# A change to a kernel

A Trainium2 kernel in raw Bass for eight cores. Each change is traced through the code before it is run; then its result is given, and at the end why.

## The inputs

From the reference program:

~~~python
D_MODEL = 1024
BATCH = 8
SEQ = 2048
DEPTH = 1
DEC_BATCH = 128
DEC_SEQ = 8
PAST_LEN = 2048
PAGE_SIZE = 128
HEAD_DIM = 64
H_FOX = 8
H_DIFF = 4
V_DIFF = 2 * HEAD_DIM
W_FOX = H_FOX * HEAD_DIM
W_DIFF_QK = H_DIFF * 2 * HEAD_DIM
W_DIFF_V = H_DIFF * V_DIFF
D_FF = -(-8 * D_MODEL // (3 * 256)) * 256
Q_BLOCK = 128
ALPHA = (2 * DEPTH) ** 0.25
BETA = (8 * DEPTH) ** -0.25
LN_EPS = 1e-5
NEG_INF = -1e30
FORGET_BIAS_INIT = 3.0
COL_SPLITS = (W_FOX, W_FOX, W_FOX, H_FOX, W_DIFF_QK, W_DIFF_QK, W_DIFF_V, D_MODEL, D_MODEL)
D_IN = sum(COL_SPLITS)
def setup_inputs(seed: int = 0) -> dict:
    key = jax.random.key(seed)
    ks = jax.random.split(key, 40)
    n_pages = PAST_LEN // PAGE_SIZE
    n_used = DEC_BATCH * n_pages
    n_phys = (5 * n_used) // 4
    def nrm(k, shape, scale=1.0):
        return jax.random.normal(k, shape, jnp.float32) * scale
    page_table = jax.random.permutation(ks[0], n_phys)[:n_used].reshape(DEC_BATCH, n_pages).astype(jnp.int32)
    return {
        "x_prompt": nrm(ks[1], (BATCH, SEQ, D_MODEL)),
        "x_sample": nrm(ks[2], (DEC_BATCH, DEC_SEQ, D_MODEL)),
        "c_prompt": nrm(ks[3], (BATCH, D_MODEL)),
        "c_sample": nrm(ks[4], (DEC_BATCH, D_MODEL)),
        "cache_k_fox": nrm(ks[5], (DEPTH, n_phys, PAGE_SIZE, H_FOX, HEAD_DIM)),
        "cache_v_fox": nrm(ks[6], (DEPTH, n_phys, PAGE_SIZE, H_FOX, HEAD_DIM)),
        "cache_logf_fox": jax.nn.log_sigmoid(FORGET_BIAS_INIT + nrm(ks[7], (DEPTH, n_phys, PAGE_SIZE, H_FOX))),
        "cache_k_diff": nrm(ks[8], (DEPTH, n_phys, PAGE_SIZE, H_DIFF, 2, HEAD_DIM)),
        "cache_v_diff": nrm(ks[9], (DEPTH, n_phys, PAGE_SIZE, H_DIFF, V_DIFF)),
        "page_table": page_table,
        "w_ada": nrm(ks[10], (DEPTH, D_MODEL, 6 * D_MODEL), 0.5 * D_MODEL ** -0.5),
        "b_ada": nrm(ks[11], (DEPTH, 6 * D_MODEL), 0.01),
        "w_in": nrm(ks[12], (DEPTH, D_MODEL, D_IN), D_MODEL ** -0.5),
        "b_forget": FORGET_BIAS_INIT + nrm(ks[13], (DEPTH, H_FOX), 0.1),
        "lambda_q1": nrm(ks[14], (DEPTH, HEAD_DIM), 0.1),
        "lambda_k1": nrm(ks[15], (DEPTH, HEAD_DIM), 0.1),
        "lambda_q2": nrm(ks[16], (DEPTH, HEAD_DIM), 0.1),
        "lambda_k2": nrm(ks[17], (DEPTH, HEAD_DIM), 0.1),
        "subln_gain": 1.0 + nrm(ks[18], (DEPTH, V_DIFF), 0.02),
        "w_branch_a": nrm(ks[19], (DEPTH, W_FOX, D_MODEL), BETA * W_FOX ** -0.5),
        "w_branch_b": nrm(ks[20], (DEPTH, W_DIFF_V, D_MODEL), BETA * W_DIFF_V ** -0.5),
        "w_out": nrm(ks[21], (DEPTH, D_MODEL, D_MODEL), BETA * D_MODEL ** -0.5),
        "ln1_gain": 1.0 + nrm(ks[22], (DEPTH, D_MODEL), 0.02),
        "ln1_bias": nrm(ks[23], (DEPTH, D_MODEL), 0.02),
        "w_ffn_gate": nrm(ks[24], (DEPTH, D_MODEL, D_FF), BETA * D_MODEL ** -0.5),
        "w_ffn_up": nrm(ks[25], (DEPTH, D_MODEL, D_FF), BETA * D_MODEL ** -0.5),
        "w_ffn_down": nrm(ks[26], (DEPTH, D_FF, D_MODEL), BETA * D_FF ** -0.5),
        "ln2_gain": 1.0 + nrm(ks[27], (DEPTH, D_MODEL), 0.02),
        "ln2_bias": nrm(ks[28], (DEPTH, D_MODEL), 0.02),
    }
~~~

## The kernel

This version passes the check below. Parts that the changes do not touch are left out, as marked.

~~~python
from contextlib import ExitStack
import numpy as np
import concourse.bass as bass
import concourse.mybir as mybir
from concourse.bass_utils import run_bass_kernel_spmd
F32 = mybir.dt.float32
BF16 = mybir.dt.bfloat16
I32 = mybir.dt.int32
AF = mybir.ActivationFunctionType
ALU = mybir.AluOpType
AX = mybir.AxisListType
NCORES = 8
D = 1024
KC = 8
T = 2048
DFF = 2816
FC = 22
DIN = 5128
NR = 17
# ... lines 20 to 24 left out
SH1, SC1 = 0, 8
G1, SH2, SC2, G2 = 0, 1024, 2048, 3072
NW, NP = 5, 7
LAG = 3
NPT = 4
# ... lines 30 to 48 stand in the diff
        t += dt
        done += w * dt
# ... lines 51 to 54 left out
    for ph, i, dt, w in LENGTHS:
        e = share[(ph, i)]
        while n < 128 and e >= t0 + (t1 - t0) * n / 127:
            at.setdefault((ph, i), []).append(ITEMS[n])
# ... lines 59 to 65 stand in the diff
        self.sem = nc.alloc_semaphore(name)
        self.n = 0
        self.at = {}
        self.last = None
    def up(self, *event, by=1):
        self.n += by
        self.at[event] = self.n
        self.last = event
        return self.sem, by
    def alias(self, *event):
        self.at[event] = self.n
# ... lines 77 to 86 left out
    def wait_ge(self, count, *event):
        value = count.at[event]
        if value > self.passed.get(count, 0):
            self.passed[count] = value
            self.eng.wait_ge(count.sem, value)
# ... lines 92 to 107 left out
        self.scalar_tensor_tensor, self.reciprocal, self.reduce_sum = eng.scalar_tensor_tensor, eng.reciprocal, eng.reduce_sum
# ... lines 109 to 113 left out
def build_program(n_phys):
# ... lines 115 to 130 left out
    w_fg = din("w_fg", [D, DFF]); w_fu = din("w_fu", [D, DFF]); w_fd = din("w_fd", [DFF, D])
# ... lines 132 to 137 left out
    mod = nc.dram_tensor("mod", [NR, 4 * D], F32, kind="Internal").ap()
    zkeep = nc.dram_tensor("zkeep", [T, D], F32, kind="Internal").ap()
# ... lines 140 to 164 stand in the diff
            te = e + 1e-3 * (k + 1)
# ... lines 166 to 172 left out
    ORDER = []
    for n, (use, free, x) in enumerate(WUSE):
        ORDER.append((max(use - WLEAD, WUSE[n - NW][1] if n >= NW else -1e6), 0, x))
    for n, (use, x) in enumerate(PUSE):
        ORDER.append((max(use - PLEAD, ss_at[(n - NP) // 4] if n >= NP else -1e6), 1, ("keys", n)))
# ... lines 178 to 190 stand in the diff
    pslot = lambda n: n % NP
    STAGE = {}
    for ph in (P1F, P1D):
        for nm, b in ph:
# ... lines 195 to 202 left out
            if nm[0] == "V":
                for t in [] if s else range(16):
                    STAGE[(base, t)] = len(STAGE)
                if s or ph is P1F:
# ... lines 207 to 213 stand in the diff
    es = ExitStack()
    with es:
# ... lines 216 to 221 left out
        modT = sb("modT", [128, 16, NR]); badaT = sb("badaT", [128, 16])
# ... lines 223 to 234 left out
        r3 = sb("r3", [128, 8 * 2176], BF16)
        r4 = sb("r4", [128, 8192], BF16)
        rp = sb("rp", [128, NP * 2048 + 2048 + 4096 + 2048 + 1024 + 2048], BF16)
        rv = sb("rv", [128, 3072], BF16)
        oS = sb("oS", [128, 1024])
        wr = [sb(f"wr{i}", [128, 2048], BF16) for i in range(NW)]
        psall = es.enter_context(nc.psum_tensor("ps", [128, 4096], F32))
        psum = [psall[:, i * 512:(i + 1) * 512] for i in range(8)]
        r1f, r3f, r4f = (r[:, :].bitcast(F32) for r in (r1, r3, r4))
        QT = r1[:, 0:16384].rearrange("p (k t) -> p k t", t=T)
        oTs = r1[:, 16384:17408].rearrange("p (k t) -> p k t", t=128)
# ... lines 246 to 257 left out
        KT = r2[:, 0:8192].rearrange("p (k t) -> p k t", t=T)
# ... lines 259 to 261 left out
        def aT(f):
            if f < 8:
                return r2[:, f * 2048:(f + 1) * 2048]
            if f < 11:
# ... lines 266 to 279 stand in the diff
        stage = [r4f[:, 2048 + i * 512:2560 + i * 512] for i in range(4)]
        xsn = r4f[:, 2048:3072].rearrange("p (k t) -> p k t", t=128); xst = r4f[:, 3072:4096].rearrange("p (k t) -> p k t", t=128)
        PT = [r4[:, i * 1024:(i + 1) * 1024].rearrange("p (x q) -> p x q", q=512) for i in range(NPT)]
# ... lines 283 to 289 left out
        sg = [r4f[:, 3072 + i * 512:3584 + i * 512] for i in range(2)]
# ... lines 291 to 294 left out
        QBD = rp[:, o:o + 2048].rearrange("p (k s c) -> p k s c", s=16, c=16); o += 2048
        biasAll = rp[:, o:o + 4096].bitcast(F32).rearrange("p (h b g) -> p h b g", b=16, g=16); o += 4096
        PTnew = rp[:, o:o + 2048].rearrange("p (b c) -> p b c", c=128); mTs = rp[:, o:o + 1024].rearrange("p (k t) -> p k t", t=128); o += 2048
        PTs = [rp[:, o + i * 512:o + i * 512 + 512].rearrange("p (j c) -> p j c", c=128) for i in range(2)]; o += 1024
        tmpS = [rp[:, o + i * 1024:o + (i + 1) * 1024].bitcast(F32) for i in range(2)]
        oAs = rp[:, o:o + 1024]; sqs = rp[:, o + 1024:o + 2048].bitcast(F32)
        gts = rp[:, 0:4096].bitcast(F32).rearrange("p (f t) -> p f t", t=128)
        abs_ = [rp[:, 4096 + i * 2048:6144 + i * 2048].rearrange("p (k n) -> p k n", n=256) for i in range(4)]
# ... lines 303 to 308 stand in the diff
        osel = rv[0:16, 1024:2048].bitcast(F32); Vs = rv[:, 2048:3072]
        aTs = rv[:, 0:FC * 128].rearrange("p (f t) -> p f t", t=128)
        zs = oS[:, :]
        accS, pgsum = ident_f, tri_f
        filled = Count(nc, "psum_filled")
        by_act = Count(nc, "written_by_act"); by_dve = Count(nc, "written_by_dve"); by_pool = Count(nc, "written_by_pool")
# ... lines 315 to 320 stand in the diff
        st_out = [Count(nc, f"stage_stored{i}") for i in range(4)]; lf_out = Count(nc, "logf_stored")
        ba_got = [Count(nc, f"bada_in_slot{i}") for i in range(2)]; mod_out = [Count(nc, f"mod_stored{i}") for i in range(2)]
        o_got = Count(nc, "sample_o_moved"); g_out = [Count(nc, f"gate_stored{i}") for i in range(4)]; g_back = Count(nc, "gates_back")
        xt_got = [Count(nc, f"x_in_slot{i}") for i in range(4)]; z_out = [Count(nc, f"z_stored{i}") for i in range(4)]
# ... lines 325 to 331 stand in the diff
        def ps(*key):
            return psum[bank.get(key, 3)]
        def even(i):
            return i % 2 == 0
        RINGS = {"g": (0, 2, 3, 4, 5, 6, 7), "s": (4, 5, 6, 7), "o": (0, 2, 3)}
        def pe_program(pe):
            held, turn, ring_now = {}, {"g": 0, "s": 0, "o": 0}, ["g"]
            def fill(ring, freed, *key):
                b = RINGS[ring][turn[ring] % len(RINGS[ring])]
                turn[ring] += 1
                if b in held:
                    pe.wait_ge(held[b][0], *held[b][1])
                held[b] = (freed, key)
                bank[key] = b
                return psum[b]
# ... lines 347 to 357 left out
            def w512(*x):
                return weights(*x)[:, :].rearrange("p (k n) -> p k n", n=512)
            def accumulate(out, pairs):
                for i, (l, r) in enumerate(pairs):
                    ins = pe.matmul(out, lhsT=l, rhs=r, start=(i == 0), stop=(i == len(pairs) - 1))
                return ins
            def done(*x):
                filled.alias("done", *x)
# ... lines 366 to 403 left out
            def tail(n):
# ... lines 405 to 410 left out
                if 2 <= n < 6:
# ... lines 412 to 415 left out
                    for q in range(2):
                        for br in range(2):
                            c0 = (2 * q + br) * 128
                            ins = accumulate(p_[:, c0:c0 + 128], [(w[:, 4 * br + k, q * 128:(q + 1) * 128], oTs[:, 4 * br + k, :]) for k in range(4)])
                    ins.then_inc(*filled.up("br", S, n - 2))
# ... lines 421 to 427 stand in the diff
                    back(S)
            def items(ph, i):
                for n in AT.get((ph, i), ()):
                    if n < 128 and even(n):
                        score(n // 2)
                    elif n < 128:
                        values(n // 2)
                    elif n == 128:
                        select(15)
                    else:
# ... lines 438 to 444 stand in the diff
                    ins = accumulate(p_[:, i * NR:(i + 1) * NR], [(w[:, k, q * 128:(q + 1) * 128], cT[:, k, :]) for k in range(KC)])
                ins.then_inc(*filled.up("ada", b))
                done("ada", b)
            filled.alias("modT")
            def project(ph, i):
                nm, b = (P1F if ph == "1f" else P1D)[i]
                base, sample, prompt = nm[0:2], ph == "1f", nm[-1] != "s"
                if nm[0] != "V":
                    w = w256(nm, b)
# ... lines 454 to 468 stand in the diff
                    for t in (list(range(16)) if prompt else []) + ([S] if sample else []):
# ... lines 470 to 512 left out
            def attend(X):
                nm = "AB"[X]
                V = Vf if X == 0 else Vd
# ... lines 516 to 525 left out
                for i in range(len(PAIRS) + LAG):
# ... lines 527 to 561 left out
                    ins.then_inc(*filled.up("v", X, i))
                    if kb == last:
# ... lines 564 to 571 stand in the diff
                ring_now[0] = "g"
            def rows(b):
                w = w256("ada", b)
                p_ = single(by_dve, "rows", b)
                accumulate(p_[0:NR, 0:256], [(cT[:, k, :], w[:, k, :]) for k in range(KC)]).then_inc(*filled.up("rows", b))
                done("ada", b)
# ... lines 578 to 607 left out
            def outproj(t):
                for h in range(2):
# ... lines 610 to 614 left out
                    if t == 15:
                        done("WO", 2 * h)
# ... lines 617 to 641 stand in the diff
# ... lines 642 to 659 left out
        def act_program(act):
# ... lines 661 to 669 left out
            def items(ph, i):
                for n in AT.get((ph, i), ()):
                    u = n // 2
                    if n < 128 and even(n):
                        act.wait_ge(by_dve, "sadd", u)
                        if u >= 2:
                            act.wait_ge(filled, "pv", u - 2)
                            act.wait_ge(by_dve, "psum", u - 2)
                        act.activation(out=PTs[u % 2], in_=tmpS[u % 2].rearrange("p (j c) -> p j c", c=128), func=AF.Exp).then_inc(*by_act.up("sexp", u))
                    elif (n < 128 and u % 4 == 0 and u) or n == 128:
                        b = u // 4 - 1
                        act.wait_ge(filled, "sel", b)
                        if b:
                            act.wait_ge(o_got, b - 1)
                        act.copy(out=osel, in_=ps("sel", b)[0:16, :]).then_inc(*by_act.up("sel", b))
                    elif n == 130:
                        act.wait_ge(filled, "oTs")
                        act.copy(out=oTs, in_=ps("oTs")[:, :].bitcast(BF16).rearrange("p (k t) -> p k t", t=128)).then_inc(*by_act.up("oTs"))
                    elif n == 136:
                        normal(S, zs)
                    elif n == 137:
                        features(S)
# ... lines 692 to 701 left out
            def features(t):
                act.wait_ge(filled, "h2T", t)
                out = oTs if t == S else QT[:, :, t * 128:(t + 1) * 128]
                act.copy(out=out, in_=ps("h2T", t)[:, :].bitcast(BF16).rearrange("p (k t) -> p k t", t=128)).then_inc(*by_act.up("h2T", t))
# ... lines 706 to 711 stand in the diff
# ... lines 712 to 743 left out
                                     in_=ps("bias", hf, q)[:, :].rearrange("p (q b g) -> p q b g", b=8, g=16)).then_inc(*by_act.up("bias", hf, q))
# ... lines 745 to 748 left out
            def attend(X):
                for i in range(len(PAIRS) + LAG):
                    if i < len(PAIRS):
# ... lines 752 to 760 left out
                        else:
                            b = bank.get(("e", X, i, 0), 4)
                            act.activation(out=PT[i % NPT][:, :, j0 * 128:512],
                                           in_=psall[:, b * 512:(b + 2) * 512].rearrange("p (x q) -> p x q", q=512)[:, :, 0:(4 - j0) * 128], func=AF.Exp,
                                           bias=biasD[:, c, kb, p:p + 1], scale=1.0).then_inc(*by_act.up("e", X, i, 1))
                            by_act.alias("e", X, i, 0)
# ... lines 767 to 774 stand in the diff
                        turned(X, c - 1)
                if X:
# ... lines 777 to 788 left out
            def branch(i):
                p, c = i // 4, i % 4
                for f in (2 * p, 2 * p + 1):
# ... lines 792 to 797 left out
                    if c == 3:
                        for br in range(2):
# ... lines 800 to 803 left out
# ... lines 804 to 825 stand in the diff
                items("1f", i)
# ... lines 827 to 846 left out
        def dve_program(dve):
            def own():
                dve.wait_ge(by_dve, *by_dve.last)
            v3 = lambda ap: ap.rearrange("p (s q) -> p s q", q=8)
            hq = lambda ap: ap.rearrange("p j (h q) -> p j h q", q=8)
            def items(ph, i):
                for n in AT.get((ph, i), ()):
                    u = n // 2
                    b, pg = u // 4, u % 4
# ... lines 856 to 861 stand in the diff
                            dve.wait_ge(by_act, "bias", 1, 1)
                        if u >= 2:
                            dve.wait_ge(by_act, "sexp", u - 2)
                        dve.tensor_tensor(out=hq(tv[:, :, 0:64]), in0=hq(sv[:, :, 0:64]),
                                          in1=biasAll[:, :, b, pg * 4:pg * 4 + 4].rearrange("p h g -> p g h").unsqueeze(3).to_broadcast([128, 4, 8, 8]), op=ALU.add)
                        dve.tensor_tensor(out=hq(tv[:, :, 64:128]), in0=hq(sv[:, :, 64:128]),
# ... lines 868 to 891 stand in the diff
                dve.reciprocal(out=small[:, 40:41], in_=ps("rl", b)[:, 0:1]).then_inc(*by_dve.up("rl", b))
# ... lines 893 to 982 left out
            def affine(t, z, tmp, out, G, B_):
# ... lines 984 to 993 stand in the diff
# ... lines 994 to 1090 left out
            def attend(X):
# ... lines 1092 to 1143 left out
                for i in range(len(PAIRS) + LAG):
# ... lines 1145 to 1156 left out
                    if kb == 4 * c + 3:
                        dve.wait_ge(filled, "o", X, c, p)
                        own()
                        if X == 0:
                            finish_fox(c, p)
                            if p == 3:
                                by_dve.alias("oAB", X, c)
# ... lines 1164 to 1171 stand in the diff
# ... lines 1172 to 1181 left out
            def rows(b):
                dve.wait_ge(filled, "rows", b)
                dve.wait_ge(ba_got[b % 2], b)
                if b >= 10:
                    dve.wait_ge(mod_out[b % 2], b - 2)
                dve.tensor_tensor(out=mrow[b % 2], in0=ps("rows", b)[0:NR, 0:256], in1=badab[b % 2], op=ALU.add).then_inc(*by_dve.up("rows", b))
            def branch(i):
                p, c = i // 4, i % 4
                for f in (2 * p, 2 * p + 1):
# ... lines 1191 to 1199 left out
                    dve.tensor_tensor(out=mT[:, f, c * 512:(c + 1) * 512], in0=gtmp[0], in1=gtmp[1], op=ALU.add).then_inc(*by_dve.up("m", f, c))
            def gate_up(f):
# ... lines 1202 to 1215 stand in the diff
                dve.wait_ge(zt_got[n % 4], t)
# ... lines 1217 to 1228 left out
            def down():
# ... lines 1230 to 1232 left out
                for t in ZTILES:
                    if t == S:
                        dve.wait_ge(bcf_got, "g2s")
# ... lines 1236 to 1241 stand in the diff
            dve.wait_ge(by_pool, "tri")
# ... lines 1243 to 1257 left out
            dve.wait_ge(by_act, "lam_exp")
# ... lines 1259 to 1271 stand in the diff
            dve.tensor_tensor(out=four(xst), in0=four(xsn), in1=row(SC1), op=ALU.mult).then_inc(*by_dve.up("hTs0"))
# ... lines 1273 to 1326 left out
        def pool_program(pool):
# ... lines 1328 to 1356 left out
            def rows(w, r0, nr, c0, ncols):
                return w[r0:r0 + nr, c0:c0 + ncols].rearrange("(k p) n -> p k n", p=128)
            def gather(out, table, index):
                return pool.indirect_dma_start(out=out, out_offset=None, in_=table, in_offset=bass.IndirectOffsetOnAxis(ap=index, axis=0))
            for x in ORDER:
# ... lines 1362 to 1374 left out
                if x[0] == "ABs":
                    if x[1] == 0:
                        pool.wait_ge(filled, "pv", 63)
# ... lines 1378 to 1383 stand in the diff
                        pool.wait_ge(filled, "h2T", S)
                    pool.dma_start(out=wd[:, f:f + 2, :], in_=rows(w_fd, f * 128, 256, 0, D)).then_inc(*wd_got.up("all", by=16))
# ... lines 1386 to 1416 left out
        def sp_program(sp):
# ... lines 1418 to 1421 left out
            def items(ph, i):
                for n in AT.get((ph, i), ()):
                    u = n // 2
                    if (n < 128 and n % 2 and u % 4 == 0 and u) or n == 128:
                        b = u // 4 - 1
                        sp.wait_ge(by_act, "sel", b)
                        sp.dma_start(out=oS[8 * b:8 * b + 8, 0:512], in_=osel[0:8, :]).then_inc(*o_got.up(b, 0, by=16))
                        sp.dma_start(out=oS[8 * b:8 * b + 8, 512:1024], in_=osel[8:16, :]).then_inc(*o_got.up(b, by=16))
                    if n == 129:
                        sp.wait_ge(filled, "pv", 63)
                        for x in range(12, 16):
                            sp.wait_ge(g_out[x % 4], x)
                        sp.dma_start(out=gts, in_=gkeep.rearrange("f p t -> p f t")).then_inc(*g_back.up("all", by=16))
                    if n == 134:
                        sp.wait_ge(filled, "br", S, 3)
                        for dst, src in ((sc2s, by_token(SC2)), (Gs, every_row(ln1g)), (Bs, every_row(ln1b)), (g1s, by_token(G1)), (sh2s, by_token(SH2))):
                            sp.dma_start(out=dst, in_=src).then_inc(*bcs_got.up("sc2", by=16))
                    if n == 130:
                        sp.wait_ge(by_dve, "oAs")
                        sp.dma_start(out=zs, in_=xs_in).then_inc(*xs2_got.up("xs", by=16))
# ... lines 1442 to 1449 left out
            sp.dma_start(out=badaT[:, :], in_=b_adaT).then_inc(*consts.up("all", by=16))
            for c in range(4):
# ... lines 1452 to 1458 stand in the diff
                        sp.wait_ge(by_act if even(k) else by_dve, "hT", (i - NX) // 8, k)
# ... lines 1460 to 1491 left out
            for i, (c, p, kb) in enumerate(PAIRS):
                if kb == 4 * c + 3:
                    b = 8 + 4 * c + p
                    if b < 23:
# ... lines 1496 to 1507 stand in the diff
                    for f in (i // 4 * 2, i // 4 * 2 + 1):
# ... lines 1509 to 1527 left out
            for t in range(16):
                sp.wait_ge(by_act, "zn", t)
                sp.dma_start(out=zkeep[t * 128:(t + 1) * 128, :], in_=xt[t % 4]).then_inc(*z_out[t % 4].up(t, by=16))
# ... lines 1531 to 1536 stand in the diff
            sp.dma_start(out=g2b, in_=every_row(mod[0:1, G2:G2 + D])).then_inc(*bcf_got.up("g2", by=16))
            def load_z(n):
                t = ZTILES[n]
                if n >= 4:
# ... lines 1541 to 1547 stand in the diff
# ... lines 1548 to 1615 left out
    return tuple(np.ascontiguousarray(o.astype(np.float32)) for o in outs)
~~~

## The check

Each version is built for the chip and then run in the instruction-level simulator with its race detector on. The run must end, and the outputs must be finite and agree with the reference within bounds. A version can fail by a data race, a semaphore race, a deadlock, NaN or inf, wrong values, a read of memory that it has not written, or a refusal by the build. The simulator fills memory that was never written with NaN and refuses most reads of bytes that still belong to an earlier tile.

## Change 1, to the kernel above

~~~diff
--- before.py
+++ after.py
@@ -30,19 +30,20 @@
 NX = 16
 S = "S"
 PAIRS = [(c, p, kb) for c in range(4) for p in range(4) for kb in range(4 * c + 4)]
-STEP = {i: n for n, i in enumerate(i for i, (c, p, kb) in enumerate(PAIRS) if kb % 4 == 2)}
+STEP = ({i: n for n, i in enumerate(i for i, (c, p, kb) in enumerate(PAIRS) if kb % 4 == 2)},
+        {i: n for n, i in enumerate(i for i, (c, p, kb) in enumerate(PAIRS) if kb == 4 * c + 3)})
 P1F = [("QA", 0), ("QA", 1), ("QBs", 0), ("QBs", 1), ("KBs", 0), ("KBs", 1), ("VBs", 0), ("KA", 0), ("KA", 1), ("VA", 0)]
 P1D = [("QB", 0), ("QB", 1), ("KB", 0), ("KB", 1), ("VB", 0)]
 LENGTHS = ([("1f", i, {"Q": 16, "K": 16, "V": 20}[n[0]] if n[-1] != "s" else 2, 0.6) for i, (n, _) in enumerate(P1F)]
-           + [("2f", i, 5.5, 0.8) for i in range(40)]
+           + [("2f", i, 5.5, 0.65) for i in range(40)]
            + [("1d", i, 15, 0.6) for i in range(5)]
-           + [("2d", i, 5, 1.0) for i in range(40)]
+           + [("2d", i, 5 * (i // 4 + 1), 1.0) for i in range(16)]
            + [("3", i, 14, 0.9) for i in range(16)]
            + [("4", i, 10, 0.5) for i in range(16)]
-           + [("F", i, 16, 0) for i in range(22)])
-FIRST_ITEM, LAST_ITEM = ("1f", 7), ("4", 5)
+           + [("F", i, 4, 0.75) for i in range(88)])
+FIRST_ITEM, LAST_ITEM = ("1f", 7), ("F", 39)
 ITEMS = [0] + [n for u in range(1, 64) for n in (2 * u, 2 * u - 1)] + [127]
-LATE = {6: [128], 7: [129], 8: [130], 9: [131, 132], 10: [133, 134], 12: [135, 136], 14: [137]}
+LATE = {40: [128], 42: [129], 44: [130], 45: [131, 132], 46: [133, 134], 50: [135, 136], 53: [137]}
 def make_plan():
     t, done, at, ends, share = 0.0, 0.0, {}, {}, {}
     for ph, i, dt, w in LENGTHS:
@@ -59,7 +60,7 @@
             n += 1
     assert n == 128
     for i in LATE:
-        at[("4", i)] = LATE[i]
+        at[("F", i)] = LATE[i]
     return at, ends
 class Count:
     def __init__(self, nc, name):
@@ -140,25 +141,26 @@
     gkeep = nc.dram_tensor("gkeep", [16, 128, 128], F32, kind="Internal").ap()
     AT, ENDS = make_plan()
     WLEAD, PLEAD = 50.0, 26.0
+    ADA = (4, 0, 5, 1, 6, 2, 7, 3)
     TURN = (3, 5)
     def blocks_of(ph, i):
         if ph == "1f" or ph == "1d":
             nm, b = (P1F if ph == "1f" else P1D)[i]
             return [(nm, 0), (nm, 1)] if nm[0] == "V" else [(nm, b)]
         if ph == "2f":
-            return [("ada", 8 + 4 * c + p) for n, (c, p, kb) in enumerate(PAIRS) if STEP.get(n) == i and kb == 4 * c + 2]
+            return [("ada", 8 + 4 * c + p) for n, (c, p, kb) in enumerate(PAIRS) if STEP[0].get(n) == i and kb == 4 * c + 2]
         if ph == "3":
             return [("GA", i // 4), ("GB", i // 4), ("AB", i // 4)] if i % 4 == 0 else []
         if ph == "4":
             return [("WO", n) for n in range(4)] if i == 0 else []
         if ph == "F":
-            return [("FG", i // 2), ("FU", i // 2)] if i % 2 == 0 else []
+            return [("FG", i // 8), ("FU", i // 8)] if i % 8 == 0 else []
         return []
-    WUSE = [(-100.0 + n, -99.0 + n, ("ada", b)) for n, b in enumerate((4, 5, 6, 7, 0, 1, 2, 3))]
+    WUSE = [(-100.0 + n, -99.0 + n, ("ada", b)) for n, b in enumerate(ADA)]
     PUSE, pv_at, ss_at = [], {}, {}
     for ph, i, dt, _ in LENGTHS:
         e = ENDS[(ph, i)]
-        held = dt * (4 if ph == "3" else 16 if ph == "4" else 2 if ph == "F" else 1)
+        held = dt * (4 if ph == "3" else 16 if ph == "4" else 8 if ph == "F" else 1)
         if ph != "2f":
             WUSE += [(e - dt, e - dt + held, x) for x in blocks_of(ph, i)]
         for k, n in enumerate(AT.get((ph, i), ())):
@@ -178,13 +180,15 @@
         ORDER.append((max(pv_at[n // 4] - PLEAD, pv_at[(n - NP) // 4] if n >= NP else -1e6), 1, ("vals", n)))
     for x in range(4):
         ORDER.append((pv_at[63] + 1, 2, ("ABs", x)))
+        ORDER.append((pv_at[63] + 2, 2, ("WOs", x)))
     for x in range(11):
-        ORDER.append((ENDS[("F", x + 2)], 2, ("WD", x)))
+        ORDER.append((ENDS[("F", 56 + 2 * x)], 2, ("WD", x)))
+        ORDER.append((ENDS[("F", 87)] + 1 + x, 2, ("late", x)))
     ORDER.sort(key=lambda o: o[0])
     ORDER = [o[2] for o in ORDER]
     WPLACE = {}
     for x in ORDER:
-        if x[0] not in ("keys", "vals", "ABs", "WD"):
+        if x[0] not in ("keys", "vals", "ABs", "WOs", "WD", "late"):
             WPLACE[x] = len(WPLACE)
     WLIST = list(WPLACE)
     wslot = lambda *x: WPLACE[x] % NW
@@ -207,7 +211,7 @@
                     STAGE[(base, S)] = len(STAGE)
     STAGED = list(STAGE)
     GATED = [(f, c) for p in range(4) for c in range(4) for f in (2 * p, 2 * p + 1)]
-    SWILIST = [(f, c) for f in range(FC) for c in (0, 1, 2, 3, S)]
+    SWILIST = [(f, c) for f in range(FC) for c in range(4)]
     SWIGLU = {x: n for n, x in enumerate(SWILIST)}
     ZTILES = list(range(16)) + [S]
     ZTURN = {t: n for n, t in enumerate(ZTILES)}
@@ -266,14 +270,14 @@
                 return r4[:, (f - 8) * 2048:(f - 7) * 2048]
             if f < 19:
                 return r3[:, (f - 11) * 2048:(f - 10) * 2048]
-            late = [wslot("FG", 10), wslot("FU", 10)]
             gone = [wslot("FG", 9), wslot("FU", 9)]
-            spare = [i for i in range(NW) if i not in late + gone]
+            spare = [i for i in range(NW) if i not in lslot + gone]
             return wr[(spare + gone)[f - 19]][:, :]
         hT = r3[:, 0:16384].rearrange("p (k t) -> p k t", t=T)
         hTs = r3[:, 16384:17408].rearrange("p (k t) -> p k t", t=128)
         xt = [r3f[:, i * 1024:(i + 1) * 1024] for i in range(4)]
         g1b, Gb, Bb, sc2b = (r3f[:, 4096 + i * 1024:5120 + i * 1024] for i in range(4))
+        lslot = [wslot("FG", 10), wslot("FU", 10)]
         Agb, Abb, g2n, b2n = (r1f[:, i * 1024:(i + 1) * 1024] for i in range(4))
         zt = [r1f[:, 4096 + i * 1024:5120 + i * 1024] for i in range(4)]
         xin = [r2[:, :].bitcast(F32)[:, i * 512:(i + 1) * 512] for i in range(NX)]
@@ -303,6 +307,8 @@
         g1s, Gs, Bs, sc2s, sh2s = (rp[:, 4096 + i * 2048:6144 + i * 2048].bitcast(F32) for i in range(5))
         h2bs = rp[:, 14336:15360]; ltmps = [rp[:, 16384 + i * 1024:17408 + i * 1024].bitcast(F32) for i in range(2)]
         htmps = rp[:, 18432:20480].bitcast(F32)
+        wos = [r3[:, 8192 + i * 2048:10240 + i * 2048].rearrange("p (k n) -> p k n", n=512) for i in range(4)]
+        sgl = [rp[:, 24576 + i * 512:25088 + i * 512].bitcast(F32).rearrange("p (f t) -> p f t", t=128) for i in range(2)]
         wd = rp[:, 0:FC * 1024].rearrange("p (f d) -> p f d", d=1024)
         g2b = rp[:, FC * 1024:FC * 1024 + 2048].bitcast(F32)
         om = rv[:, 0:1024].bitcast(F32); KsT = rv[:, 0:1024].rearrange("p (k t) -> p k t", t=128)
@@ -315,6 +321,7 @@
         w_got = [Count(nc, f"weights_in_slot{i}") for i in range(NW)]
         k_got = [Count(nc, f"keys_in_slot{i}") for i in range(NP)]; v_got = [Count(nc, f"values_in_slot{i}") for i in range(NP)]
         wd_got = Count(nc, "down_weights_landed"); ab_got = Count(nc, "sample_branch_weights_landed")
+        wos_got = Count(nc, "sample_out_weights_landed"); late_got = Count(nc, "sample_ffn_weights_landed")
         consts = Count(nc, "constants_landed"); conds = Count(nc, "conditions_landed"); ptabs = Count(nc, "page_table_landed")
         wfa_got = Count(nc, "wfa_landed"); lg_got = Count(nc, "past_logf_landed")
         x_got = [Count(nc, f"xT_in_slot{i}") for i in range(NX)]; xs_got = Count(nc, "xsT_landed")
@@ -325,7 +332,7 @@
         bc_got = Count(nc, "rows_landed"); bc2_got = Count(nc, "rows_landed_late"); bcs_got = Count(nc, "sample_rows_landed")
         bcf_got = Count(nc, "ffn_rows_landed"); zt_got = [Count(nc, f"z_in_slot{i}") for i in range(4)]
         y_out = [Count(nc, f"y_stored{i}") for i in range(4)]; ys_out = Count(nc, "ys_stored"); xs2_got = Count(nc, "xs_landed")
-        every = [filled, by_act, by_dve, by_pool, *w_got, *k_got, *v_got, wd_got, ab_got, consts, conds, ptabs, wfa_got, lg_got, *x_got, xs_got, *st_out,
+        every = [filled, by_act, by_dve, by_pool, *w_got, *k_got, *v_got, wd_got, ab_got, wos_got, late_got, consts, conds, ptabs, wfa_got, lg_got, *x_got, xs_got, *st_out,
                  lf_out, *ba_got, *mod_out, o_got, *g_out, g_back, *xt_got, *z_out, bc_got, bc2_got, bcs_got, bcf_got, *zt_got, *y_out,
                  ys_out, xs2_got]
         bank = {}
@@ -421,7 +428,8 @@
                 if n in (6, 7):
                     h = n - 6
                     pe.wait_ge(by_dve, "mTs", 3)
-                    ws = [w512("WO", 2 * h + i) for i in range(2)]
+                    pe.wait_ge(wos_got, "all")
+                    ws = wos[2 * h:2 * h + 2]
                     p_ = fill("g", by_dve, "out", S, h)
                     accumulate(p_[:, :], [(mTs[:, k, :], ws[k // 4][:, k % 4, :]) for k in range(8)]).then_inc(*filled.up("out", S, h))
                 if n == 8:
@@ -438,7 +446,7 @@
                         tail(n - 129)
             pe.wait_ge(by_dve, "cT")
             p_ = fill("g", by_dve, "modT")
-            for b in (4, 5, 6, 7, 0, 1, 2, 3):
+            for b in ADA:
                 w = w256("ada", b)
                 for q in range(2):
                     i = (SC1 if b >= 4 else SH1) + 2 * (b % 4) + q
@@ -454,15 +462,15 @@
                     for c in (list(range(4)) if prompt else []) + ([S] if sample else []):
                         if c == S:
                             pe.wait_ge(by_dve, "hTs")
-                        else:
-                            pe.wait_ge(by_act, "hT", c, 6)
-                            pe.wait_ge(by_dve, "hT", c, 7)
                         h, n = (hTs, 128) if c == S else (hT[:, :, c * 512:(c + 1) * 512], 512)
                         for f in (2 * b, 2 * b + 1):
                             who = by_dve if (c == S and nm[0] == "Q") or (nm[0] == "Q" and not even(f)) else by_act
                             p_ = fill("g", who, base, f, c)
-                            accumulate(p_[:, 0:n], [(w[:, k, (f % 2) * 128:(f % 2 + 1) * 128], h[:, k, :]) for k in range(KC)]).then_inc(
-                                *filled.up(base, f, c))
+                            for k in range(KC):
+                                if c != S:
+                                    pe.wait_ge(by_act if even(k) else by_dve, "hT", c, k)
+                                ins = pe.matmul(p_[:, 0:n], lhsT=w[:, k, (f % 2) * 128:(f % 2 + 1) * 128], rhs=h[:, k, :], start=k == 0, stop=k == KC - 1)
+                            ins.then_inc(*filled.up(base, f, c))
                     done(nm, b)
                 else:
                     ws = [w512(nm, x) for x in range(2)]
@@ -564,8 +572,8 @@
                         filled.alias("o", X, c, p)
                         if X == 0:
                             rows(8 + c * 4 + p)
-                    if i in STEP:
-                        items("2f" if X == 0 else "2d", STEP[i])
+                    if i in STEP[X]:
+                        items("2f" if X == 0 else "2d", STEP[X][i])
                     if c and p == 0 and kb == TURN[X]:
                         turned(c - 1)
                 turned(3)
@@ -617,25 +625,39 @@
                         done("WO", 2 * h + 1)
             def gate_up(f):
                 ws, q = (w256("FG", f // 2), w256("FU", f // 2)), slice((f % 2) * 128, (f % 2 + 1) * 128)
-                for c in (0, 1, 2, 3, S):
-                    h, n = (oTs, 128) if c == S else (QT[:, :, c * 512:(c + 1) * 512], 512)
+                for c in range(4):
                     if f == 0:
-                        pe.wait_ge(by_act, "h2T", S if c == S else 4 * c + 3)
+                        pe.wait_ge(by_act, "h2T", 4 * c + 3)
                     for x in range(2):
                         p_ = fill("g", (by_act, by_dve)[x], "gu", f, c, x)
-                        accumulate(p_[:, 0:n], [(ws[x][:, k, q], h[:, k, :]) for k in range(KC)]).then_inc(*filled.up("gu", f, c, x))
-                if f % 2:
-                    done("FG", f // 2)
-                    done("FU", f // 2)
+                        accumulate(p_[:, :], [(ws[x][:, k, q], QT[:, k, c * 512:(c + 1) * 512]) for k in range(KC)]).then_inc(*filled.up("gu", f, c, x))
+                    if f % 2 and c == 3:
+                        done("FG", f // 2)
+                        done("FU", f // 2)
+                    items("F", 4 * f + c)
+            def late_gate_up(x):
+                pe.wait_ge(late_got, x)
+                pe.wait_ge(by_act, "h2T", S)
+                p_ = fill("g", by_dve, "late", x)
+                for i in range(2):
+                    for g in range(2):
+                        w = wr[lslot[g]][:, :].rearrange("p (k n) -> p k n", n=256)
+                        ins = accumulate(p_[:, (2 * i + g) * 128:(2 * i + g + 1) * 128], [(w[:, k, i * 128:(i + 1) * 128], oTs[:, k, :]) for k in range(KC)])
+                ins.then_inc(*filled.up("late", x))
             def down():
                 for t in ZTILES:
                     for h in range(2):
                         if h == 0:
                             pe.wait_ge(wd_got, "all")
-                            pe.wait_ge(by_dve, "a", FC - 1, S if t == S else t // 4)
+                            if t == S:
+                                pe.wait_ge(by_dve, "late", 10)
+                            else:
+                                pe.wait_ge(by_dve, "a", FC - 1, t // 4)
                         p_ = fill("g", by_dve, "down", t, h)
                         accumulate(p_[:, :], [((aTs[:, f, :] if t == S else aT(f)[:, t * 128:(t + 1) * 128]), wd[:, f, h * 512:(h + 1) * 512])
                                               for f in range(FC)]).then_inc(*filled.up("down", t, h))
+                    if t != S and t < 11:
+                        late_gate_up(t)
             for i in range(len(P1F)):
                 project("1f", i)
                 items("1f", i)
@@ -706,6 +728,7 @@
             def h_by_features(c):
                 for k in range(0, KC, 2):
                     i = c * 8 + k
+                    act.wait_ge(by_dve, "modT", k // 2)
                     act.wait_ge(x_got[i % NX], c, k)
                     act.activation(out=hT[:, k, c * 512:(c + 1) * 512], in_=xin[i % NX], func=AF.Identity, bias=modT[:, SH1 + k, 0:1],
                                    scale=modT[:, SC1 + k, 0:1]).then_inc(*by_act.up("hT", c, k))
@@ -767,8 +790,8 @@
                     if i < LAG:
                         continue
                     c, p, kb = PAIRS[i - LAG]
-                    if i - LAG in STEP:
-                        items("2f" if X == 0 else "2d", STEP[i - LAG])
+                    if i - LAG in STEP[X]:
+                        items("2f" if X == 0 else "2d", STEP[X][i - LAG])
                     if X and kb == 3 and i > LAG + 3:
                         inverse_rms(*PAIRS[i - LAG - 4][0:2])
                     if c and p == 0 and kb == TURN[X]:
@@ -804,22 +827,27 @@
                             act.activation(out=gst[n % 4], in_=ps("gate", f, S, br)[:, 0:128], func=AF.Tanh, scale=0.5).then_inc(
                                 *by_act.up("gate", f, S, br))
             def gate_up(f):
-                for c in (0, 1, 2, 3, S):
+                for c in range(4):
                     u = SWIGLU[(f, c)]
-                    n = 128 if c == S else 512
                     act.wait_ge(filled, "gu", f, c, 0)
                     if u >= 2:
                         act.wait_ge(by_dve, "a", *SWILIST[u - 2])
                     if u == 0:
                         for x in range(12, 16):
                             act.wait_ge(g_out[x % 4], x)
-                    act.activation(out=sg[u % 2][:, 0:n], in_=ps("gu", f, c, 0)[:, 0:n], func=AF.Silu).then_inc(*by_act.up("gu", f, c, 0))
+                    act.activation(out=sg[u % 2], in_=ps("gu", f, c, 0)[:, :], func=AF.Silu).then_inc(*by_act.up("gu", f, c, 0))
+                    items("F", 4 * f + c)
             def down():
                 for t in ZTILES:
+                    if t != S and t < 11:
+                        act.wait_ge(filled, "late", t)
+                        if t >= 2:
+                            act.wait_ge(by_dve, "late", t - 2)
+                        act.activation(out=sgl[t % 2], in_=ps("late", t)[:, :].rearrange("p (f x t) -> p f x t", x=2, t=128)[:, :, 0, :], func=AF.Silu).then_inc(
+                            *by_act.up("late", t))
                     deviation(20 + 4 * (ZTURN[t] % 2), "ln2", t)
             act.wait_ge(by_dve, "lam_sum")
             act.activation(out=small[:, 2:4], in_=small[:, 0:2], func=AF.Exp).then_inc(*by_act.up("lam_exp"))
-            act.wait_ge(by_dve, "modT")
             h_by_features(0)
             for i in range(len(P1F)):
                 project("1f", i)
@@ -856,6 +884,8 @@
                     if n < 128 and even(n):
                         tv = tmpS[u % 2].rearrange("p (j c) -> p j c", c=128)
                         sv = ps("sadd", u)[:, :].rearrange("p (j c) -> p j c", c=128)
+                        if u:
+                            add_up(u - 1)
                         dve.wait_ge(filled, "ss", u)
                         if u == 0:
                             own()
@@ -868,24 +898,31 @@
                                           in1=alibS[:, pg * 4:pg * 4 + 4, :].unsqueeze(3).to_broadcast([128, 4, 8, 8]), op=ALU.add).then_inc(
                             *by_dve.up("sadd", u))
                     elif n < 128:
-                        by_key = PTs[u % 2].rearrange("p j c -> p c j")
-                        dve.wait_ge(by_act, "sexp", u)
-                        if pg == 0:
-                            if b:
-                                dve.wait_ge(filled, "acc", b - 1)
-                            dve.reduce_sum(out=accS[:, :], in_=by_key, axis=AX.X).then_inc(*by_dve.up("psum", u))
-                        else:
-                            own()
-                            dve.reduce_sum(out=pgsum[:, :], in_=by_key, axis=AX.X).then_inc(*by_dve.up("pgsum", u))
-                            own()
-                            dve.tensor_tensor(out=accS[:, :], in0=accS[:, :], in1=pgsum[:, :], op=ALU.add).then_inc(*by_dve.up("psum", u))
+                        if u == 63:
+                            add_up(u)
                         if pg == 3:
-                            dve.wait_ge(by_dve, "PTnew", 7)
-                            own()
-                            dve.tensor_tensor(out=accS[:, :], in0=accS[:, :], in1=PTnew[:, b, :], op=ALU.add).then_inc(*by_dve.up("psum", u))
                             normalize(b)
                     elif n >= 129:
                         tail(n - 129)
+            def add_up(u):
+                b, pg, by_key = u // 4, u % 4, PTs[u % 2].rearrange("p j c -> p c j")
+                dve.wait_ge(by_act, "sexp", u)
+                if pg == 0:
+                    if b:
+                        dve.wait_ge(filled, "acc", b - 1)
+                    else:
+                        own()
+                        dve.wait_ge(by_act, "bias", 1, 1)
+                    dve.reduce_sum(out=accS[:, :], in_=by_key, axis=AX.X).then_inc(*by_dve.up("psum", u))
+                else:
+                    own()
+                    dve.reduce_sum(out=pgsum[:, :], in_=by_key, axis=AX.X).then_inc(*by_dve.up("pgsum", u))
+                    own()
+                    dve.tensor_tensor(out=accS[:, :], in0=accS[:, :], in1=pgsum[:, :], op=ALU.add).then_inc(*by_dve.up("psum", u))
+                if pg == 3:
+                    dve.wait_ge(by_dve, "PTnew", 7)
+                    own()
+                    dve.tensor_tensor(out=accS[:, :], in0=accS[:, :], in1=PTnew[:, b, :], op=ALU.add).then_inc(*by_dve.up("psum", u))
             def normalize(b):
                 dve.wait_ge(filled, "acc", b)
                 own()
@@ -984,10 +1021,12 @@
                 scaled(16 if t == S else 4 * (t % 2), z, tmp, out, G, B_, "h2G", "h2", "ln1", t)
             def h_by_features(c):
                 for k in range(1, KC, 2):
-                    i = c * 8 + k
-                    dve.wait_ge(x_got[i % NX], c, k)
-                    dve.tensor_scalar(out=hT[:, k, c * 512:(c + 1) * 512], in0=xin[i % NX], scalar1=modT[:, SC1 + k, 0:1], scalar2=modT[:, SH1 + k, 0:1],
-                                      op0=ALU.mult, op1=ALU.add).then_inc(*by_dve.up("hT", c, k))
+                    h_tile(c, k)
+            def h_tile(c, k):
+                i = c * 8 + k
+                dve.wait_ge(x_got[i % NX], c, k)
+                dve.tensor_scalar(out=hT[:, k, c * 512:(c + 1) * 512], in0=xin[i % NX], scalar1=modT[:, SC1 + k, 0:1], scalar2=modT[:, SH1 + k, 0:1],
+                                  op0=ALU.mult, op1=ALU.add).then_inc(*by_dve.up("hT", c, k))
             def project(ph, i):
                 nm, b = (P1F if ph == "1f" else P1D)[i]
                 base, sample, prompt = nm[0:2], ph == "1f", nm[-1] != "s"
@@ -1164,8 +1203,8 @@
                             rows(8 + c * 4 + p)
                         else:
                             finish_diff(c, p)
-                    if i - LAG in STEP:
-                        items("2f" if X == 0 else "2d", STEP[i - LAG])
+                    if i - LAG in STEP[X]:
+                        items("2f" if X == 0 else "2d", STEP[X][i - LAG])
                     if X and kb == 2 and i > LAG + 2:
                         squares(*PAIRS[i - LAG - 3][0:2])
                     if c and p == 0 and kb == TURN[X]:
@@ -1202,14 +1241,17 @@
                 if f == 11:
                     for t in range(12, 16):
                         dve.wait_ge(z_out[t % 4], t)
-                for c in (0, 1, 2, 3, S):
+                for c in range(4):
                     u = SWIGLU[(f, c)]
-                    n = 128 if c == S else 512
-                    out = aTs[:, f, :] if c == S else aT(f)[:, c * 512:(c + 1) * 512]
                     dve.wait_ge(filled, "gu", f, c, 1)
                     dve.wait_ge(by_act, "gu", f, c, 0)
-                    dve.tensor_tensor(out=out, in0=ps("gu", f, c, 1)[:, 0:n], in1=sg[u % 2][:, 0:n], op=ALU.mult).then_inc(*by_dve.up("a", f, c))
+                    dve.tensor_tensor(out=aT(f)[:, c * 512:(c + 1) * 512], in0=ps("gu", f, c, 1)[:, :], in1=sg[u % 2], op=ALU.mult).then_inc(*by_dve.up("a", f, c))
                     by_dve.alias("gu", f, c, 1)
+                    items("F", 4 * f + c)
+            def late_gate_up(x):
+                dve.wait_ge(by_act, "late", x)
+                dve.tensor_tensor(out=aTs[:, 2 * x:2 * x + 2, :], in0=ps("late", x)[:, :].rearrange("p (f x t) -> p f x t", x=2, t=128)[:, :, 1, :],
+                                  in1=sgl[x % 2], op=ALU.mult).then_inc(*by_dve.up("late", x))
             def sum2(t):
                 n = ZTURN[t]
                 z = zt[n % 4]
@@ -1236,6 +1278,8 @@
                     sum2(t)
                     z = zt[ZTURN[t] % 4]
                     scaled(20 + 4 * (ZTURN[t] % 2), z, z, z, g2n, b2n, "zg", "y", "ln2", t)
+                    if t != S and t < 11:
+                        late_gate_up(t)
             dve.memset(QBD[:, :, :, :], 0.0).then_inc(*by_dve.up("zeros"))
             dve.wait_ge(conds, "c")
             dve.tensor_copy(out=cT[:, :, :], in_=ccf).then_inc(*by_dve.up("cT"))
@@ -1259,13 +1303,17 @@
             dve.tensor_tensor(out=small[:, 4:5], in0=small[:, 3:4], in1=small[:, 2:3], op=ALU.subtract).then_inc(*by_dve.up("lam_diff"))
             own()
             dve.tensor_scalar_add(out=lamc[:, 0:1], in0=small[:, 4:5], scalar1=-LAMBDA_INIT).then_inc(*by_dve.up("lamc"))
-            dve.wait_ge(filled, "modT")
-            dve.tensor_tensor(out=modT[:, :, :], in0=ps("modT")[:, 0:16 * NR].rearrange("p (i r) -> p i r", r=NR),
-                              in1=badaT[:, :].unsqueeze(2).to_broadcast([128, 16, NR]), op=ALU.add).then_inc(*by_dve.up("mod_sum"))
-            own()
-            dve.tensor_scalar_add(out=modT[:, 8:16, :], in0=modT[:, 8:16, :], scalar1=1.0).then_inc(*by_dve.up("modT"))
-            own()
-            h_by_features(0)
+            for q in range(4):
+                dve.wait_ge(filled, "ada", q)
+                sc, sh = slice(SC1 + 2 * q, SC1 + 2 * q + 2), slice(SH1 + 2 * q, SH1 + 2 * q + 2)
+                p_ = ps("modT")[:, 0:16 * NR].rearrange("p (i r) -> p i r", r=NR)
+                dve.scalar_tensor_tensor(out=modT[:, sc, :], in0=p_[:, sc, :], scalar=1.0, in1=badaT[:, sc].unsqueeze(2).to_broadcast([128, 2, NR]), op0=ALU.add,
+                                         op1=ALU.add)
+                dve.tensor_tensor(out=modT[:, sh, :], in0=p_[:, sh, :], in1=badaT[:, sh].unsqueeze(2).to_broadcast([128, 2, NR]), op=ALU.add).then_inc(
+                    *by_dve.up("modT", q))
+                own()
+                h_tile(0, 2 * q + 1)
+            by_dve.alias("modT")
             dve.wait_ge(xs_got, "xsT")
             four = lambda ap: ap.rearrange("p k (b q) -> p k b q", q=8)
             row = lambda i: modT[:, i:i + 8, 1:NR].unsqueeze(3).to_broadcast([128, 8, 16, 8])
@@ -1378,6 +1426,20 @@
                     for br, w in ((0, w_ba), (1, w_bb)):
                         pool.dma_start(out=abs_[x[1]][:, 4 * br:4 * br + 4, :], in_=rows(w, 0, 512, x[1] * 256, 256)).then_inc(*ab_got.up("all", by=16))
                     continue
+                if x[0] == "WOs":
+                    if x[1] == 0:
+                        pool.wait_ge(by_dve, "h2", 15)
+                    pool.dma_start(out=wos[x[1]], in_=rows(w_out, (x[1] % 2) * 512, 512, (x[1] // 2) * 512, 512)).then_inc(*wos_got.up("all", by=16))
+                    continue
+                if x[0] == "late":
+                    if x[1] == 0:
+                        pool.wait_ge(filled, "done", "FU", 10)
+                    else:
+                        pool.wait_ge(filled, "late", x[1] - 1)
+                    for g, w in ((0, w_fg), (1, w_fu)):
+                        pool.dma_start(out=wr[lslot[g]][:, :].rearrange("p (k n) -> p k n", n=256), in_=rows(w, 0, D, x[1] * 256, 256)).then_inc(
+                            *late_got.up(x[1], by=16))
+                    continue
                 if x[0] == "WD":
                     f = 2 * x[1]
                     if f == 0:
@@ -1452,7 +1514,7 @@
                 for k in range(KC):
                     i = c * 8 + k
                     if i == 4:
-                        sp.wait_ge(filled, "ada", 0)
+                        sp.wait_ge(filled, "ada", 5)
                     if i == 8:
                         sp.wait_ge(filled, "ada", 2)
                     if i >= NX:
@@ -1496,12 +1558,12 @@
                         load_bias(b + 1)
                     sp.wait_ge(by_dve, "rows", b)
                     sp.dma_start(out=mod[:, (b - 8) * 256:(b - 7) * 256], in_=mrow[b % 2]).then_inc(*mod_out[b % 2].up(b, by=16))
-                if i in STEP:
-                    items("2f", STEP[i])
+                if i in STEP[0]:
+                    items("2f", STEP[0][i])
             for i in range(len(P1D)):
                 project("1d", i)
                 items("1d", i)
-            for i in range(40):
+            for i in range(16):
                 items("2d", i)
             for i in range(16):
                 if i % 4 == 3:
@@ -1531,6 +1593,8 @@
                 if t + 3 < 16:
                     load_x(t + 3)
                 items("4", t)
+            for n in range(88):
+                items("F", n)
             sp.wait_ge(by_dve, "h2", S)
             sp.wait_ge(by_act, "zn", S)
             sp.wait_ge(filled, "h2T", S)
@@ -1541,7 +1605,7 @@
                     sp.wait_ge(y_out[n % 4], ZTILES[n - 4])
                 src = zs if t == S else zkeep[t * 128:(t + 1) * 128, :]
                 sp.dma_start(out=zt[n % 4], in_=src).then_inc(*zt_got[n % 4].up(t, by=16))
-            sp.wait_ge(filled, "gu", FC - 1, S, 1)
+            sp.wait_ge(filled, "gu", FC - 1, 3, 1)
             load_z(0)
             for dst, src in ((Agb, ln1g), (Abb, ln1b), (g2n, ln2g), (b2n, ln2b)):
                 sp.dma_start(out=dst, in_=every_row(src)).then_inc(*bcf_got.up("all", by=16))
~~~

### Trace

1. Hunks in order.
- Plan: `STEP` becomes a pair; "2f" weight 0.65; "2d" has 16 steps; "F" has 88; `LAST_ITEM` is ("F", 39); `LATE` moves to F40..F53.
- `ADA = (4, 0, 5, 1, 6, 2, 7, 3)`; pool order gains "WOs" and "late"; WD moves to F56 + 2x.
- `SWILIST` drops S; `lslot`, `wos` (r3) and `sgl` (rp) are new, with counts `wos_got` and `late_got`.
- PE: out S reads `wos`; `ADA` order; hT waits per k; items inside `gate_up`; `late_gate_up`.
- ACT: `modT` waits per pair; items in F; late Silu.
- DVE: `add_up` split out and moved; `h_tile`; `modT` made in four quarters; `late_gate_up`.
- Pool: loads for "WOs" and "late". SP: waits "ada" 5 at i == 4; 16 "2d" steps; 88 "F" steps; last wait on ("gu", 21, 3, 1).

2. Plan counts. `kb % 4 == 2` occurs c+1 times per (c,p): 4·(1+2+3+4) = 40. `kb == 4 * c + 3` occurs 16 times, c-major, matching `5 * (i // 4 + 1)`. PE, ACT and DVE use `STEP[X]`; SP uses `STEP[0]` and `range(16)`. F index 4f+c runs 0..87 on PE, ACT, DVE and SP. The counts agree.

3. `add_up`. ITEMS runs 0, 2, 1, 4, 3, ..., 126, 125, 127. Item 2u now adds u-1 before sadd u. At u = 1, `add_up(0)` waits sexp 0, which waits only on sadd 0, already emitted. At u = 4, item 8 does `add_up(3)`, then item 7 does `normalize(0)`. `add_up(4)` comes at item 10 and waits ("acc", 0), already met by `normalize(0)`. At the end, item 126 adds 62 and item 127 adds 63 before `normalize(15)`. ACT's sexp u wants ("psum", u-2), emitted at item 2(u-1). This closes.

4. `wos` covers r3 8192..16384, over g1b, Gb, Bb and sc2b. Pool waits `by_dve, "h2", 15` first, after the prompt's DVE uses of those rows. Can aT(15..18), the same bytes, overtake the readers? The readers are tail 6 and 7 (n = 135, 136) at F50, f = 12. DVE writes aT(15) only after PE's "gu" for f = 15, later on the PE queue and count. `pe.wait_ge(wos_got, "all")` covers four DMAs, 64. This closes.

5. `lslot`. The last five F blocks FU8, FG9, FU9, FG10, FU10 occupy five distinct slots. aT(19) takes FU8's slot (last read at f = 17), aT(20) and aT(21) the FG9 and FU9 slots (last read at f = 19). Late loads use only the FG10 and FU10 slots, after `filled, "done", "FU", 10`; load x waits ("late", x-1). `late_got` rises 32 per x, and x+1 is not issued until PE has consumed x, so no mixed count can satisfy a wait.

6. Late compute. `sgl` ends at 25088 + 512 = 25600, exactly rp's 14336+2048+4096+2048+1024+2048 = 25600. It lies over tmpS[1] and sqs, dead by then: PE's late 0 follows its wait on DVE's ("a", 21, 0). `wd` plus `g2b` end at 24576. PSUM columns (2i+g)·128 match "(f x t)" with x = 2. DVE takes one PSUM operand, and waits ACT before freeing the bank. In `down`, PE issues down t then late t; ACT does Silu t then the deviation; DVE does sum2, scaled, late. ACT's wait on ("late", t-2) points backward. No cycle appears. PE's S tile waits ("late", 10).

7. Pool order. ABs waits pv 63 (PE at F39); WD 0 waits h2T S (PE at F53). FG5 and FU5 have keys by F31 and FG6 by about F35, ahead of ABs. FG7, FU7 and FG8 sort before ENDS F56. PE reaches F39 without anything behind the first wait and F53 without anything behind the second.

8. Per-k hT waits. Even k wait on ACT's ("hT", c, k), odd k on DVE's. Producers emit them in increasing k, and the second f finds them passed. SP gates i = 4 on "ada" 5, third in `ADA`, and i = 8 on "ada" 2, sixth; neither depends on x tiles.

9. One "2d" position is less visible. At c = 0, kb = 3 is now an items step, and ACT runs items before `inverse_rms` of the previous pair there. Whether DVE needs that result before its own items lies in omitted lines (1145-1156 and `finish_diff`). No verdict rests on it.

10. modT. PE takes one bank: `p_ = fill("g", by_dve, "modT")`. For all eight blocks it writes `p_[:, i * NR:(i + 1) * NR]`, i from `(SC1 if b >= 4 else SH1) + 2 * (b % 4) + q`, incrementing ("ada", b) after each. Blocks 4, 0 fill i = 8, 9, 0, 1; blocks 5, 1 fill 10, 11, 2, 3. Data for quarter 0 is complete at ("ada", 0), since 4 precedes 0. The bytes DVE reads are right: `sc` = 8..10 and `sh` = 0..2.

11. Quarter operations: `scalar_tensor_tensor` has one PSUM input and SBUF `badaT`, which is legal. `own()` waits on ("modT", q), attached to the second operation; `h_tile(0, 2q+1)` also reads the scale of the first, earlier on the strict FIFO. ACT waits ("modT", k // 2). The alias ("modT",) falls after the four quarters, so the bank's next owner waits for every read.

12. What orders DVE's quarter 0 read against PE's next block? DVE waits `filled, "ada", 0` and reads `ps("modT")`. PE then goes on to block 5, and its only printed gate is `w256("ada", b)`, the weight landing. No printed wait on `by_dve` stands between blocks, and the hold from `fill` guards only the next owner. So block 5's matmuls into columns 170..203 and DVE's read of columns 136..169 and 0..33 are unordered. All are on 128 partitions of one 2 KiB bank: 16·17·4 = 1088 bytes.

13. Does disjointness of columns excuse this? The Trainium skill's PSUM page says a TensorE write and a VectorE read in one bank and quadrant collide even at disjoint columns, and that guarding must be by bank and quadrant, not address. Different quadrants would be clean, but both accesses span all four. The before version waited for the whole "modT" fill, so it had no such pair. The pair repeats for q = 1 and 2; at q = 3 PE is done with the bank.

14. Data survive if the accesses happen not to coincide: `start` clears bits, not data, and each group finishes before the next. Slow weight landings may keep the accesses apart in time. The order is still missing, so a detector that works by bank sees it. One that works by bytes would not.

15. Weighing. The late weights, `wos`, items and `add_up` close on printed lines. The one defect on the page is the quarterly `ps("modT")` read while PE still fills that bank, and it comes in the opening work. Step 9 remains a smaller unknown. The forecast is a PSUM bank conflict, with doubt about the detector's granularity.

Verdict before the run: it fails with a data race (chance of passing: 37 in 100).

### Result

The version failed with a data race.

~~~text
PsumBankConflict: PSUM bank conflict (core 0): PE WRITE(ps) and the earlier DVE READ(ps) both use PSUM bank 0, partitions 0-31, and nothing orders them: the earlier instruction is DVE instruction #15 and engine PE is only synchronized with DVE instructions through #2.
Prior Instruction I-14862 : DVE TensorTensor out=[dt.float32@modT_set:[[272, 128], [1, 34]]] in=[dt.float32@ps_set:[[4096, 128], [1, 34]], dt.float32@badaT_set:[[16, 128], [1, 2], [0, 17]]] op=AluOpType.add  update:S[written_by_dve]++1
Current Instruction I-80 :  PE Matmult out=[dt.float32@ps_set+170:[[4096, 128], [1, 17]]] in=[dt.bfloat16@cT_set:[[136, 128], [1, 17]], dt.bfloat16@wr2_set:[[2048, 128], [1, 128]]] start_tensor_calc=True stop_tensor_calc=False tile_size=(128, 128) tile_position=(0, 0) 
~~~

## Trying a fix

Step 12 found this. DVE #15 is quarter 0's `tensor_tensor` over 34 words from `ps_set`; the PE write at `ps_set+170` is block 5, i = 10, 10·17 = 170. PE has synchronized only through DVE #2. Each quarter needs its own bank; a wait between blocks would serialize the quarters.

~~~diff
--- before.py
+++ after.py
@@ -446,6 +446,7 @@
                         tail(n - 129)
             pe.wait_ge(by_dve, "cT")
-            p_ = fill("g", by_dve, "modT")
             for b in ADA:
+                if b >= 4:
+                    p_ = fill("g", by_dve, "modT", b - 4)
                 w = w256("ada", b)
                 for q in range(2):
@@ -1307,5 +1308,5 @@
                 dve.wait_ge(filled, "ada", q)
                 sc, sh = slice(SC1 + 2 * q, SC1 + 2 * q + 2), slice(SH1 + 2 * q, SH1 + 2 * q + 2)
-                p_ = ps("modT")[:, 0:16 * NR].rearrange("p (i r) -> p i r", r=NR)
+                p_ = ps("modT", q)[:, 0:16 * NR].rearrange("p (i r) -> p i r", r=NR)
                 dve.scalar_tensor_tensor(out=modT[:, sc, :], in0=p_[:, sc, :], scalar=1.0, in1=badaT[:, sc].unsqueeze(2).to_broadcast([128, 2, NR]), op0=ALU.add,
                                          op1=ALU.add)
~~~

Quarters 0 to 3 take four successive banks of ring "g", each filled by blocks q + 4 and q before ("ada", q). The next owner waits for by_dve ("modT", q), attached to the quarter's second read. Later "g" fills shift by three turns, which `held` should guard. The larger risk is a later fault in the moved items or late weights, hidden because the first run stopped so early. Chance of passing: 70 in 100.

The patched version deadlocked.

~~~text
DeadlockException: Deadlock detected!
simulate(): machine quiescent with 5 timeline(s) still parked — deadlock:
  Core 0: DVE waits for ACT, ACT waits for DVE.
  Core 0: DVE is stuck at I-15798 (EventSemaphore, just before kernel.py:1176): written_by_act (Sem101) is 484 and must be >= 487. ACT I-13685 (Activation, kernel.py:701) would add 1, but comes 1 instruction after I-13684, where ACT is stuck; 522 more instructions would add to it.
  Core 0: ACT is stuck at I-13684 (EventSemaphore, just before kernel.py:701): written_by_dve (Sem102) is 404 and must be >= 414. DVE I-15800 (TensorTensor, kernel.py:1176) would add 1, but comes 2 instructions after I-15798, where DVE is stuck; 884 more instructions would add to it.
[cut]
~~~

### A second try, on top of the first

The bank conflict is gone; a deadlock it hid now shows, the unknown of step 9. ACT (count 404, needs 414 from DVE) is held just before `kernel.py:701`, which recounts to the Exp of ACT's `items`. DVE (count 484, needs 487 from ACT) is held at 1176, inside a left-out helper before `attend`'s loop, likely `root_mean_square`. The Exp itself gives 485, so two increments after it are needed, likely those of `inverse_rms`. At c = 0, kb = 3 is now a `STEP[1]` step: ACT runs `items`, waiting for "sadd", before the previous pair's `inverse_rms`; DVE runs `root_mean_square` before `items`. The new `STEP[1]` set this off; items formerly ran at kb = 2. ACT must give the earlier result first. Swapping its two calls keeps the 16-step plan, and only c = 0 has both.

~~~diff
--- before.py
+++ after.py
@@ -792,8 +792,8 @@
                         continue
                     c, p, kb = PAIRS[i - LAG]
+                    if X and kb == 3 and i > LAG + 3:
+                        inverse_rms(*PAIRS[i - LAG - 4][0:2])
                     if i - LAG in STEP[X]:
                         items("2f" if X == 0 else "2d", STEP[X][i - LAG])
-                    if X and kb == 3 and i > LAG + 3:
-                        inverse_rms(*PAIRS[i - LAG - 4][0:2])
                     if c and p == 0 and kb == TURN[X]:
                         turned(X, c - 1)
~~~

DVE calls `squares` for the previous pair at kb = 2, before the `root_mean_square` it is held in, so `inverse_rms` should find its input and let DVE go on to "sadd", which then frees ACT's Exp. PE has only `turned` after its items there, so nothing it owes should come later. Counts follow the emission order. The risk is a further fault in the F items, the late weights or the omitted helpers. Chance of passing: 76 in 100.

The patched version passed the check.

The pass confirms both patches together: four banks for the quarters, then `inverse_rms` ahead of `items`. It does not show which `inverse_rms` operations gave the missing counts; that and `root_mean_square` as DVE's place were guesses at left-out lines. The patched version, not run on a chip, cures both faults and keeps the quarterly reads and the 16 steps. It gives up three more turns of ring "g", and ACT's `items` at c = 0 now follow `inverse_rms`.

## Why change 1 failed

The rule is from the Trainium skill's PSUM page: accesses by two engines must be kept apart by bank and quadrant, not by address. The first kernel was protected by `dve.wait_ge(filled, "modT")`, after all eight blocks. On a chip, not run, the page says such an overlap raises an error and mostly gives readers wrong data.

The second fault has its own rule: where two in-order engines wait on each other, at least one must emit what the other is waiting for before its own wait, or neither can go on. Items at kb = 2 had kept this order at c = 0.

The trace in hindsight. The forecast was right. Steps 12 and 13 decided the first fault and hold. Step 14's doubt is settled: the check works by bank. Step 12's claim that no wait on DVE lies between blocks rested partly on the unprinted `w256`; the run bears it out. Step 9 named the place of the second fault, and the next run turned its unknown into a deadlock. Step 15 was wrong to list the items among the parts that close: at c = 0 of the second attention their new place did not. The patched version then passed.

To carry over. When a consumer's single wait for a whole PSUM fill is split so that it reads finished parts early, check whether the producer still writes the same bank and quadrant; disjoint columns do not help, and a part that is read early must lie in another bank or other quadrants than the writes still to come, or the producer must wait for the read. When work moves to another loop step, compare its place among the calls of that step on every engine.
